# A change to a kernel

A Trainium2 kernel in raw Bass. Each change is traced through the code before it is run; then its result is given, and at the end why.

## The inputs

From the reference program:

~~~python
D_MODEL = 1024
BATCH = 1
SEQ = 128
DEPTH = 2
DEC_BATCH = 1
DEC_SEQ = 256
PAST_LEN = 128
GRID_W = 64
N_ATTN_LAYERS = (DEPTH + 1) // 2
N_FOURIER_LAYERS = DEPTH // 2
HEAD_DIM = 64
ATTN_WIDTH = D_MODEL // 2
N_HEADS = ATTN_WIDTH // HEAD_DIM
N_KV_HEADS = N_HEADS // 4
KV_GROUPS = N_HEADS // N_KV_HEADS
KV_WIDTH = N_KV_HEADS * HEAD_DIM
WINDOW = 128
Q_BLOCK = 128
POOL_WINDOWS = (2, 4, 8, 16)
POOL_GROUPS = len(POOL_WINDOWS)
POOL_WIDTH = D_MODEL // 2
POOL_GROUP_DIM = POOL_WIDTH // POOL_GROUPS
MIX_IN_A = ATTN_WIDTH + 2 * KV_WIDTH + POOL_WIDTH
MIX_OUT_A = ATTN_WIDTH + POOL_WIDTH
FOURIER_GROUPS = 4
FOURIER_WIDTH = D_MODEL
FOURIER_GROUP_DIM = FOURIER_WIDTH // FOURIER_GROUPS
N_EXPERT_GROUPS = 4
EXPERTS_PER_GROUP = 4
N_EXPERTS = N_EXPERT_GROUPS * EXPERTS_PER_GROUP
TOP_K = 2
D_EXPERT = D_MODEL // 2
ROPE_THETA = 10000.0
EPS = 1e-6
NEG = -1e30
kernel_name = "hybrid_dit_window_pool_fourier_hmoe_step"
~~~

The reference program's inputs, by name, type and shape:

~~~text
x_prompt: float32 [1, 128, 1024]
x_sample: float32 [1, 256, 1024]
cache_k: float32 [1, 1, 128, 2, 64]
cache_v: float32 [1, 1, 128, 2, 64]
c: float32 [1, 1024]
c_ctx: float32 [1024]
ada_w: float32 [2, 1024, 6144]
ada_b: float32 [2, 6144]
norm_mix: float32 [2, 1024]
norm_ffn: float32 [2, 1024]
a_w_in: float32 [1, 1024, 1280]
a_q_norm: float32 [1, 64]
a_k_norm: float32 [1, 64]
a_sink: float32 [1, 8]
pool_w: float32 [1, 4, 128, 128]
pool_scale: float32 [1, 512]
a_w_out: float32 [1, 1024, 1024]
f_w_in: float32 [1, 1024, 1024]
f_w_out: float32 [1, 1024, 1024]
router_g_w: float32 [2, 1024, 4]
router_g_b: float32 [2, 4]
router_e_w: float32 [2, 1024, 16]
router_e_b: float32 [2, 16]
moe_w1: float32 [2, 16, 1024, 512]
moe_w3: float32 [2, 16, 1024, 512]
moe_w2: float32 [2, 16, 512, 1024]
~~~

## The kernel

This version passes the check below. Parts that the changes do not touch are left out, as marked.

~~~python
from contextlib import ExitStack
import concourse.bass as bass
from concourse import mybir
import numpy as np
F32 = mybir.dt.float32
F32R = mybir.dt.float32r
BF16 = mybir.dt.bfloat16
I32 = mybir.dt.int32
ALU = mybir.AluOpType
ACT = mybir.ActivationFunctionType
AX = mybir.AxisListType
P = 128
D = 1024
KT = D // P
L = 2
# ... lines 16 to 18 left out
NT = TOK // P
# ... lines 20 to 30 left out
NE = 16
NG = 4
EPG = 4
DE = 512
FC = DE // P
FG = 4
FD = D // FG
HALF = 512
BLK = 64
PAIRS = 2 * TOK
NPAIR = NE // 2
# ... lines 42 to 44 left out
END_PARTS = [(0, HALF), (HALF, HALF + HALF // 2), (HALF + HALF // 2, D)]
# ... lines 46 to 51 left out
NS = 7
SLOT = KT * HALF
# ... lines 54 to 84 left out
    half, nf = HD // 2, HD // 4
# ... lines 86 to 144 left out
class Turns:
# ... lines 146 to 148 left out
        self.last = {}
        self.of = {}
    def fill(self, key, who, bank=None, whole=True):
# ... lines 152 to 154 left out
        before = None
        if bank in self.last:
            _, _, who0, k0, _ = self.of[self.last[bank]]
            assert k0 is not None
            before = (who0, k0)
        self.of[key] = [bank, None, who, None, before]
        self.last[bank] = key
# ... lines 162 to 177 left out
        self.last = {}
def plan():
# ... lines 180 to 195 left out
    def norm(s, *tiles, step=t.add):
        for t_ in tiles:
            for q in range(2):
                step(("norm", s, t_, q), "dve" if q else "act")
    def project(l):
        for hh in range(2):
# ... lines 202 to 289 left out
    def values(i, half, between=None):
# ... lines 291 to 346 left out
def build(nc, x_prompt, x_sample, cache_k, cache_v, ada_w,
# ... lines 348 to 363 left out
    N_WIN = [1, 5, 6]
# ... lines 365 to 377 left out
    with ctx:
# ... lines 379 to 390 left out
        def sem(name):
            return ctx.enter_context(nc.semaphore(name))
        ring = sb("ring", [P, NS, SLOT])
# ... lines 394 to 400 left out
        before_bf, ones_bf = (sb(f"{k}_bf", [P, P], BF16)[:, :] for k in ("before", "ones"))
# ... lines 402 to 461 left out
        aT = zone(FC * 2 * BLK).rearrange("p (k s) -> p k s", k=FC)
# ... lines 463 to 469 left out
        h_low = sb_over("h_low", [P, NT, D], F32R, "h")
        high_in = NT * QUAD
        assert high_in + 2 * D + HIGH_SPLIT <= N_ATT
        h_high = [sb_over(f"h_high{t}", [P, D], F32R, "special", high_in + t * D) for t in range(2)]
        h_high.append(sb_over("h_high2", [P, HIGH_SPLIT], F32R, "special", high_in + 2 * D))
        h_high.append(sb_over("h_high3", [P, D - HIGH_SPLIT], F32R, "Z", high_at))
# ... lines 476 to 480 left out
        def high_pieces(t, hh):
            cuts = [HALF * hh, HALF * (hh + 1)]
            if t == NT - 1 and cuts[0] < HIGH_SPLIT < cuts[1]:
                cuts.insert(1, HIGH_SPLIT)
            return list(zip(cuts[:-1], cuts[1:]))
        assert start["ckT_in"] == start["pool_ws"] + 4 * NPG * P and start["cv"] == start["ckT_in"] + 4 * KVW
        Sel = sb_over("Sel", [P, NT, QUAD], F32R, "pool_ws")
        scratch = special[:, 0:D]
# ... lines 489 to 521 left out
        ys = sb_over("ys", [P, 2, D], F32R, "T")
        Cs = sb_over("Cs", [P, 2, TOK], F32R, "T", 2 * D)
        wg = sb_over("wg", [P, D], F32, "T", D)
# ... lines 525 to 535 left out
        banks = [ctx.enter_context(nc.psum_tensor(f"bank{i}", [P, HALF], F32)) for i in range(8)]
        psA, psH = banks[0:2]
        psX, psD, psK = banks[2:4], banks[4:6], banks[6:8]
        psB = [*psK, *psX, psH, psK[0]]
        psB_end = [*psK, psX[1], psH, psX[0], *psD, *psK]
        end_banks = [*psD, psA]
        arrived = [sem(f"arrived{i}") for i in range(NS)]
        arrived_late = [sem(f"arrived_late{i}") for i in range(NS)]
        small_in = sem("small_in")
        params_in = sem("params_in")
        x_in = [sem(f"x_in{t}") for t in range(NT)]
        special_in = sem("special_in")
        full = sem("full")
        act_emptied = sem("act_emptied")
        dve_emptied = sem("dve_emptied")
        emptied = {"act": act_emptied, "dve": dve_emptied}
# ... lines 552 to 571 left out
        x_ready = sem("x_ready")
# ... lines 573 to 578 left out
        out_done = sem("out_done")
        kv_out_done = sem("kv_out_done")
        steps = ("sel_ready",
# ... lines 582 to 585 left out
                 "up_full",
# ... lines 587 to 597 left out
                 "back_out")
        pairs = [{k: sem(f"{k}_{l}") for k in steps} for l in range(L)]
        overs = [{k: sem(f"over_{k}_{l}") for k in steps + ("weights", "done")} for l in range(L)]
        block = ctx.enter_context(nc.Block())
        def expert_item(n):
# ... lines 603 to 610 stand in the diff
                if m < 4:
                    return pairs[l]["up_full" if half else "up_half"], 2 * p + m // 2 + 1
                return pairs[l]["down_full"], 2 * p + half + 1 + (p == NPAIR - 1 and half)
            for m in range(len(ADA)):
                if ada_at(m) == n:
                    return full, turn[("ada", m)][1]
            for c, m in enumerate(N_WIN):
                if m == n:
                    return full, turn[("z", c, NT - 1)][1]
            for first, keys in ((N_WOUT, [("out", 0, c, NT - 1) for c in range(2)]),
                                (N_FIN, [("uT", 4 * c + 3) for c in range(2)]),
                                (N_FOUT, [("out", 1, c, NT - 1) for c in range(2)])):
                if first <= n < first + len(keys):
                    return full, turn[keys[n - first]][1]
        def read_turn(n):
            return turn[("gate", n, 1) if ADA[n][1] in GATE_CHUNKS else ("adaT", n)]
        def stage_bank(key, e):
            bank, n, who, k, before = turn[key]
            taken[who] += 1
            assert k == taken[who], "an engine empties its banks in the plan's order"
            e.wait_ge(full, n)
            return banks[bank]
        taken = {"act": 0, "dve": 0}
        loads = {small_in: 0, params_in: 0}
# ... lines 635 to 640 stand in the diff
                if n >= NS:
                    sp.wait_ge(*last_use(n - NS))
                sp.dma_start(ring[:, n % NS, 0:src.shape[1]], src).then_inc(arrived[n % NS], 16)
            def parameters():
                for l in range(L):
                    small_load(sp, router_w[:, l, :, 0:NG], router_g_w[l].rearrange("(k p) n -> p k n", p=P), params_in)
                    small_load(sp, router_w[:, l, :, NG:NG + NE], router_e_w[l].rearrange("(k p) n -> p k n", p=P), params_in)
                    small_load(sp, router_b[0:NG, l:l + 1], router_g_b[l:l + 1, :].rearrange("a n -> n a"), params_in)
                    small_load(sp, router_b[NG:NG + NE, l:l + 1], router_e_b[l:l + 1, :].rearrange("a n -> n a"), params_in)
                small_load(sp, sink_in[:, :], a_sink[0:1, :].to_broadcast([P, NH]), params_in)
                small_load(sp, qk_gain[:, 0, :], a_q_norm[0:1, :].to_broadcast([P, HD]), params_in)
                small_load(sp, qk_gain[:, 1, :], a_k_norm[0:1, :].to_broadcast([P, HD]), params_in)
                small_load(sp, pool_ws[:, :, :], pool_w[0].rearrange("g c d -> c g d"), params_in)
                small_load(sp, ckT_in[:, :], cache_k[0, 0].rearrange("s h d -> s (h d)"), params_in)
                small_load(sp, cv[:, :], cache_v[0, 0].rearrange("s h d -> s (h d)"), params_in)
                sp.dma_start(special[:, 0:N_ATT], att_const).then_inc(special_in, 16)
            small_load(sp, rows[:, :], row_in[0:N_ROWS, :], small_in)
            small_load(sp, brows[:, :], row_in[N_ROWS:N_ROWS + N_BROWS, :], small_in)
            small_load(sp, cst[:, :], const, small_in)
            def z_part(j):
                w = KT * W_IN_COLS[0] // 4
                landed = z_weights[j] if j < 3 else arrived[N_WIN[0]]
                sp.dma_start(ring[:, N_WIN[0], w * j:w * (j + 1)], w_in_items[0][:, w * j:w * (j + 1)]).then_inc(landed, 16)
            sp.dma_start(ring[:, 0, 0:SLOT // 2], before0[0][:, 0:SLOT // 2]).then_inc(ada_first, 16)
            sp.dma_start(ring[:, 0, SLOT // 2:], before0[0][:, SLOT // 2:]).then_inc(arrived[0], 16)
            z_part(0)
            for t in range(1, NT):
                sp.dma_start(x[:, t, :], x_sample[0, (t - 1) * P:t * P, :]).then_inc(x_in[t], 16)
            for j in range(1, 4):
                weights(j + 1, before0[j + 1])
                z_part(j)
            for n, src in enumerate(before0):
                if n > 4:
                    weights(n, src)
                if n == NS - 1:
                    sp.wait_ge(zeroed, 1)
                    parameters()
            for l in range(L):
                n0, s, o = n_exp[l], pairs[l], overs[l]
# ... lines 680 to 691 stand in the diff
                        expert(2 * p + u, 6 * p + k, w)
                sp.wait_ge(plan_ready, l + 1)
                blocks = sp.value_load(plan_i[0:1, NOV:NOV + 1], min_val=0, max_val=NOV)
                with sp.If(blocks > 0):
                    with sp.Fori(0, NOV) as j:
                        with sp.If(j < blocks):
                            sp.wait_ge(s["down_full"], 2 * (NPAIR - 1))
                            sp.wait_ge(o["done"], j + 1)
                            ex = sp.value_load(plan_i[0:1, bass.ds(j, 1)], min_val=0, max_val=NE - 1)
                            for m, w in enumerate((moe_w1, moe_w3, moe_w2)):
                                sp.dma_start(ring[:, m, :], w[l, bass.ds(ex, 1), :, :].rearrange("a p n -> p (a n)"))\
# ... lines 703 to 715 stand in the diff
            gp.memset(router_w[:, :, :, :], 0.0)
            gp.memset(router_b[:, :], 0.0)
            gp.memset(cond[:, :, :], 0.0).then_inc(zeroed, 1)
            gp.wait_ge(kv_out_ready, 1)
# ... lines 720 to 722 left out
        def _(act):
# ... lines 724 to 726 left out
            def rms(s, t):
                if s == 0:
                    act.wait_ge(x_in[t], 16)
                else:
                    act.wait_ge(x_ready, NT * (s - 1) + t + 1)
                act.activation(h[:, t, :], x[:, t, :], ACT.Square, accum_out=stat[:, 0, t:t + 1])
                act.drain()
                act.activation(stat[:, 1, t:t + 1], stat[:, 0, t:t + 1], ACT.Sqrt, scale=1.0 / D, bias=con("eps"))\
# ... lines 735 to 740 left out
            def ada_read(n):
                l, cc = ADA[n]
                if cc in GATE_CHUNKS:
                    s = 2 * l + (cc >= 10)
                    if s > 0:
                        act.wait_ge(x_ready, NT * s)
                    for k in range(2):
                        b = stage_bank(("gate", n, k), act)
                        emptied_inc(act.activation(gate_b[:, k, HALF * (cc % 2):HALF * (cc % 2 + 1)], b[:, :], ACT.Copy))
            def ada(n0, n1):
                for n in range(n0, n1):
                    ada_product(n)
                    if n > n0:
                        ada_read(n - 1)
                ada_read(n1 - 1)
            def affine(s, t):
                l, f = s // 2, s % 2
                act.wait_ge(affine_ready, 4 * (s + 1))
                b = stage_bank(("norm", s, t, 0), act)
# ... lines 760 to 764 left out
            def first_affine(j, t):
                key = ("norm", 0, t, j // 2)
# ... lines 767 to 874 left out
            def moe(l):
                def silu(s, p):
                    act.wait_ge(s["up_full"], 2 * p + 1)
# ... lines 878 to 883 left out
                def hidden_cols(s, p):
                    act.wait_ge(s["mid_full"], p + 1)
                    act.activation(aT, psA[:, :].rearrange("p (k s) -> p k s", k=FC), ACT.Copy).then_inc(s["act_cols"], 1)
# ... lines 887 to 890 left out
                def pair(s, p, b):
                    silu(s, p)
                    comb_copy(s, p, b, 2 * BLK)
                    hidden_cols(s, p)
                s, o = pairs[l], overs[l]
# ... lines 896 to 899 left out
                for p in range(NPAIR - 1):
                    pair(s, p, p % 2)
                    down_high(s, p, 2 * BLK)
                act.wait_ge(plan_ready, l + 1)
                blocks = act.value_load(plan_i[0:1, NOV:NOV + 1], min_val=0, max_val=NOV)
                with act.If(blocks > 0):
                    with act.Fori(0, NOV) as j:
                        with act.If(j < blocks):
                            act.wait_ge(o["up_full"], 2 * j + 1)
                            act.activation(sil, psA[:, :], ACT.Silu).then_inc(o["silu_out"], 1)
                            comb_copy(o, j, 0, BLK)
                            hidden_cols(o, j)
                            down_high(o, j, BLK)
                pair(s, NPAIR - 1, 1)
                down_high(s, NPAIR - 1, 2 * BLK, END_PARTS)
            for l in range(L):
# ... lines 916 to 957 left out
                ada_product(n + 1)
                ada_read(n)
                ada_read(n + 1)
                moe(l)
# ... lines 962 to 967 stand in the diff
                dve.drain()
            def emptied_inc(ins):
                ins.then_inc(dve_emptied, 1)
            def bc(ap, *shape):
                return ap.to_broadcast([P, *shape])
            def norm(s, t):
                dve.wait_ge(rms_ready, NT * s + t + 1)
                dve.reciprocal(stat[:, 0, t:t + 1], stat[:, 1, t:t + 1])
                settle()
                dve.tensor_scalar(h[:, t, :], x[:, t, :], stat[:, 0, t:t + 1], None, ALU.mult).then_inc(normed, 1)
            def affine(s, t):
                l, f = s // 2, s % 2
                b = stage_bank(("norm", s, t, 1), dve)
# ... lines 981 to 986 left out
            def first_affine(j, t):
                key = ("norm", 0, t, j // 2)
# ... lines 989 to 1014 left out
            def ada(n0, n1):
                for n in range(n0, n1):
                    ada_read(n)
            def low_part(l, i):
                for hh in range(2):
                    dve.wait_ge(h_high_out, 2 * NT * l + 2 * i + hh + 1)
                    b = stage_bank(("tokens", l, i, hh), dve)
                    for a, e in high_pieces(i, hh):
                        last = dve.tensor_tensor(h_low[:, i, a:e], b[:, a - HALF * hh:e - HALF * hh], high(i, a, e), ALU.subtract)
                    emptied_inc(last)
            def gated_add(l):
                dve.wait_ge(act_emptied, turn[("gate", MIX_GATE[l] + 1, 1)][3])
                for hh in range(2):
                    for i in range(NT):
                        b = stage_bank(("out", l, hh, i), dve)
                        cs = slice(HALF * hh, HALF * (hh + 1))
                        n = NT * hh + i
                        gated = scratch[:, HALF * (n % 2):HALF * (n % 2 + 1)]
                        emptied_inc(dve.tensor_tensor(gated, b[:, :], gate_b[:, min(i, 1), cs], ALU.mult))
                        settle()
                        last = dve.tensor_tensor(x[:, i, cs], x[:, i, cs], gated, ALU.add)
                        if hh == 1:
                            last.then_inc(x_ready, 1)
# ... lines 1038 to 1162 left out
            def moe(l):
# ... lines 1164 to 1168 left out
                def hidden(s, p):
                    dve.wait_ge(s["silu_out"], p + 1)
                    dve.wait_ge(s["up_full"], 2 * p + 2)
# ... lines 1172 to 1192 left out
                def add_back(s, p, out):
                    for n in range(2 * NT):
                        dve.wait_ge(s["back_full"], p * (2 * NT) + (n + 1))
                        a = x[:, n // 2, HALF * (n % 2):HALF * (n % 2 + 1)]
                        dve.tensor_tensor(a, a, out[n][:, :], ALU.add).then_inc(s["back_out"], 1)
                    settle()
                def last_back(n, i):
                    a, e = END_PARTS[n]
                    j = NT * n + i
                    dve.wait_ge(s["back_full"], (NPAIR - 1) * 2 * NT + j + 1)
                    dve.tensor_tensor(x[:, i, a:e], x[:, i, a:e], psB_end[j][:, 0:e - a], ALU.add)\
                       .then_inc(s["back_out"], 1)
                def end_part(op, n):
                    op(s, NPAIR - 1, 2 * BLK, n, *END_PARTS[n])
                def pair(s, p, b):
                    q, half = p // 2, p % 2
                    if 0 < p < NPAIR - 1:
                        down_parts(s, p - 1, 2 * BLK)
# ... lines 1211 to 1220 left out
                    weights_and_gates(s, p, b, 2 * BLK)
# ... lines 1222 to 1224 left out
                s, o = pairs[l], overs[l]
                dve.sem_inc(o["done"], 1)
                dve.wait_ge(s["gathered"], 4)
                dve.wait_ge(act_emptied, turn[("gate", LAST_GATE[l] + 1, 1)][3])
                for p in range(NPAIR - 1):
                    pair(s, p, p % 2)
                down_parts(s, NPAIR - 2, 2 * BLK)
                dve.wait_ge(plan_ready, l + 1)
                blocks = dve.value_load(plan_i[0:1, NOV:NOV + 1], min_val=0, max_val=NOV)
                with dve.If(blocks > 0):
                    add_back(o, 0, 3 * psK)
                    with dve.Fori(0, NOV) as j:
                        with dve.If(j < blocks):
                            one_hot(o, BLK)
                            settle()
                            weighted(o, BLK)
                            dve.wait_ge(o["gathered"], j + 1)
                            dve.tensor_copy(xT[:, 0, :, 0:BLK], psX[0][:, :].rearrange("p (k s) -> p k s", k=KT))\
                               .then_inc(o["x_cols"], 1)
                            dve.wait_ge(o["silu_out"], j + 1)
                            dve.wait_ge(o["up_full"], 2 * j + 2)
                            dve.tensor_tensor(a_s, sil, psH[:, :], ALU.mult).then_inc(o["prod_out"], 1)
                            weights_and_gates(o, j, 0, BLK)
                            down_parts(o, j, BLK)
                            add_back(o, j + 1, 3 * psK)
                            dve.drain().then_inc(o["done"], 1)
                    dve.memset(Cs[:, 0, :].bitcast(F32), 0.0)
                dve.drain().then_inc(sums_ready, 1)
                pair(s, NPAIR - 1, 1)
# ... lines 1254 to 1260 left out
                end_part(gated_part, 2)
                last_back(0, 2)
                end_part(low_part_of, 2)
                for i in range(NT):
# ... lines 1265 to 1274 stand in the diff
            dve.tensor_copy(ones_bf, con("ones"))
            dve.memset(Ms[:, NT, :], 0.0)
            b = stage_bank("rows", dve)
            dve.wait_ge(zeroed, 1)
            dve.tensor_copy(colv[:, :], b[:, 0:N_ROWS])
            dve.tensor_copy(bcol[:, :], b[:, P:P + N_BROWS])
            for k, r in enumerate((R_CCTX, R_C)):
                last = dve.tensor_copy(cond[:, :, k], b[:, 2 * P + r:2 * P + r + KT])
            emptied_inc(last)
            norm(0, 0)
            ada_read(0)
            first_affine(0, 0)
            norm(0, 1)
            norm(0, 2)
# ... lines 1289 to 1293 left out
            for cc in range(len(W_IN_COLS)):
                for i in range(NT):
                    if turn[("z", cc, i)][2] == "dve":
                        b = stage_bank(("z", cc, i), dve)
                        w, a = W_IN_COLS[cc], sum(W_IN_COLS[:cc])
# ... lines 1299 to 1426 left out
        def _(pe):
            def begin(key):
                bank, n, who, k, before = turn[key]
                if before is not None:
                    pe.wait_ge(emptied[before[0]], before[1])
# ... lines 1432 to 1435 left out
            def item(n, w=HALF):
                pe.wait_ge(arrived[n % NS], 16 * (n // NS + 1))
# ... lines 1438 to 1480 left out
            def norm(s, *tiles):
                for t in tiles:
                    pe.wait_ge(normed, NT * s + t + 1)
                    for q in range(2):
                        b = begin(("norm", s, t, q))
                        for k in range(4):
                            j = 4 * q + k
                            last = pe.transpose(b[:, k * P:(k + 1) * P], h[:, t, j * P:(j + 1) * P], ident)
                        last.then_inc(full, 1)
# ... lines 1490 to 1521 left out
            def route(l):
                pe.wait_ge(params_in, loads[params_in])
                logits = begin(("logits", l))
                for t in range(NT):
# ... lines 1526 to 1528 left out
                    for k in range(KT):
                        q = k % 4
                        cs = slice(t * P, (t + 1) * P)
                        last = pe.matmul(logits[32 * q:32 * q + 32, cs], router_w[:, l, k, :], T[:, k, cs],
                                         start=(k < 4), stop=(k >= 4), skip_group_check=True)
# ... lines 1534 to 1547 left out
                pe.matmul(b[:, 0:(NT + 1) * NE], before_bf, Ms.rearrange("p t e -> p (t e)"),
                          start=True, stop=False, skip_group_check=True)
                for t in range(NT):
                    later = NT - t
                    last = pe.matmul(b[:, (t + 1) * NE:(NT + 1) * NE], ones_bf,
                                     Ms[:, t, :].unsqueeze(1).to_broadcast([P, later, NE]),
                                     start=False, stop=(t == NT - 1), skip_group_check=True)
# ... lines 1555 to 1557 left out
            def moe(l):
                s, o = pairs[l], overs[l]
                n0 = n_exp[l]
                for who, k in of_gather[l]:
                    pe.wait_ge(emptied[who], k)
                def first_gather():
                    for t in range(NT):
                        pe.wait_ge(s["sel_ready"], t + 1)
                        for part in range(2):
                            if (t, part) == (NT - 1, 1):
                                pe.wait_ge(dve_emptied, turn[("tokens", l, NT - 1, 1)][3])
                            for k in range(2):
                                rows_ = (high(t, k * P, (k + 1) * P), h_low[:, t, k * P:(k + 1) * P])[part]
                                last = pe.matmul(psX[0][:, k * QUAD:(k + 1) * QUAD], rows_, Sel[:, t, 0:QUAD],
                                                 start=(t + part + k == 0), stop=(t == NT - 1 and part == 1),
                                                 skip_group_check=True)
                    last.then_inc(s["gathered"], 1)
                def gather(s, out, k0, k1, w):
                    for k in range(k0, k1):
                        for t in range(NT):
                            for part in range(2):
                                rows_ = (high(t, k * P, (k + 1) * P), h_low[:, t, k * P:(k + 1) * P])[part]
                                last = pe.matmul(out[:, (k - k0) * w:(k - k0 + 1) * w], rows_, Sel[:, t, 0:w],
                                                 start=(t == 0 and part == 0), stop=(t == NT - 1 and part == 1))
# ... lines 1582 to 1589 left out
                def up_part(out, b, s0, ws, k0, k1):
                    for k in range(k0, k1):
                        for u, w in enumerate(ws):
                            last = pe.matmul(out[BLK * u:BLK * (u + 1), :], xT[:, b, k, s0 + BLK * u:s0 + BLK * (u + 1)],
                                             w[:, k, :], start=(k == 0), stop=(k == KT - 1), skip_group_check=True)
                    return last
                def middle(s):
                    for k in range(FC):
                        last = pe.transpose(psA[:, k * P:(k + 1) * P], a_s[:, k * P:(k + 1) * P], ident)
                    last.then_inc(s["mid_full"], 1)
                def combine_rows(s, s0, w):
# ... lines 1601 to 1611 stand in the diff
                        last = pe.matmul(bank[:, 0:e - a], Cs[0:w, b, t * P:(t + 1) * P], ys[0:w, part, a:e],
                                         start=(part == 0), stop=(part == 1))
                    last.then_inc(s["back_full"], 1)
                def back(s, n, b, w, bank):
                    hh = n % 2
                    back_columns(s, n // 2, HALF * hh, HALF * (hh + 1), b, w, bank)
                def pair(p):
# ... lines 1619 to 1636 stand in the diff
                            pe.wait_ge(s["x_cols"], 4)
                            up_part(out, q % 2, s0, weights(k), KT - 2, KT).then_inc(s["up_full"], 1)
                        else:
                            up_part(out, q % 2, s0, weights(k), KT // 2, KT).then_inc(s["up_full"], 1)
                    def backs(n0, n1):
                        for n in range(n0, n1):
# ... lines 1643 to 1647 left out
                            if n == 2 and not late:
# ... lines 1649 to 1651 left out
                            if n == 5:
                                pe.wait_ge(s["back_out"], added + 1)
                            back(s, n, 1 - b, 2 * BLK, psB[n])
# ... lines 1655 to 1658 left out
                    s0 = 2 * BLK * half
# ... lines 1660 to 1662 left out
                    if p >= 2:
                        pe.wait_ge(s["back_out"], added)
                    combine_rows(s, s0, 2 * BLK)
                    if not late:
# ... lines 1667 to 1670 left out
                    if not late and not first:
                        gather_step(4 * (q + 1) + 2 * half + 1)
                    if not first:
                        backs(0, 2)
                    pe.wait_ge(s["prod_out"], p + 1)
                    middle(s)
                    if first:
                        gather_step(4 * (q + 1) + 2 * half + 1)
                    else:
# ... lines 1680 to 1686 stand in the diff
                            j = NT * n + t
                            if j > 6:
                                pe.wait_ge(s["back_out"], (NPAIR - 1) * 2 * NT + j - 6)
                            back_columns(s, t, *END_PARTS[n], 1, 2 * BLK, psB_end[j])
                    arrive(4, 0)
# ... lines 1692 to 1698 stand in the diff
                        done.then_inc(s["down_full"], 1)
                        return
                    pe.wait_ge(s["comb_out"], NPAIR)
                    for k in range(FC):
                        done = down(k, 1, ws, *END_PARTS[1])
                    done.then_inc(s["down_full"], 1)
                    pe.wait_ge(s["back_out"], (NPAIR - 1) * 2 * NT)
# ... lines 1706 to 1711 stand in the diff
                    last_backs(2)
                first_gather()
                for n in range(1, 4):
                    gather_step(n)
                pe.wait_ge(act_emptied, marks[l]["act"])
                pe.wait_ge(dve_emptied, marks[l]["dve"])
                for p in range(NPAIR - 1):
# ... lines 1719 to 1721 left out
                with pe.If(blocks > 0):
                    pe.wait_ge(s["comb_out"], NPAIR - 1)
                    pe.wait_ge(s["down_out"], 2 * (NPAIR - 1))
                    pe.wait_ge(s["back_out"], (NPAIR - 2) * 2 * NT)
                    pe.wait_ge(s["act_cols"], NPAIR - 1)
                    for n in range(2 * NT):
                        if n >= 2:
                            pe.wait_ge(o["back_out"], n - 1)
                        back(o, n, 0, 2 * BLK, psK[n % 2])
                    with pe.Fori(0, NOV) as j:
                        with pe.If(j < blocks):
                            pe.wait_ge(o["sel_ready"], j * NT + NT)
# ... lines 1734 to 1740 stand in the diff
                            pe.wait_ge(o["prod_out"], j + 1)
                            middle(o)
                            combine_rows(o, 0, BLK)
# ... lines 1744 to 1750 stand in the diff
                            for n in range(2 * NT):
                                pe.wait_ge(o["back_out"], j * (2 * NT) + (2 * NT + n - 1))
                                back(o, n, 0, BLK, psK[n % 2])
                pair(NPAIR - 1)
            pe.wait_ge(zeros_ready, 1)
            for _ in range(3):
                pe.matmul(banks[7][:, :], zeros[:, 0:P], zeros[:, P:P + HALF], start=True, stop=True)
# ... lines 1758 to 1764 left out
            for _ in range(2):
                pe.matmul(banks[7][:, 0:HALF // 2], zeros[:, 0:P], zeros[:, P:P + HALF // 2], start=True, stop=True)
            def norm_part(i, q):
                pe.wait_ge(normed, i + 1)
                b = begin(("norm", 0, i, q))
# ... lines 1770 to 1772 left out
            def z_part(j, i):
                if j < 3:
                    pe.wait_ge(z_weights[j], 16)
                    w = ring[:, N_WIN[0], :].rearrange("p (k n) -> p k n", k=KT)
                else:
                    w = item(N_WIN[0], W_IN_COLS[0])
# ... lines 1779 to 1787 left out
            def keep_warm(n, w=HALF):
# ... lines 1789 to 1792 left out
            keep_warm(1, HALF // 2)
# ... lines 1794 to 1813 left out
            for cc in range(1, len(W_IN_COLS)):
                wd = W_IN_COLS[cc]
                w = item(N_WIN[cc], wd)
# ... lines 1817 to 1830 left out
            for g in range(NPG):
                b = begin(("pool", g))
                cs = slice(U0 + g * P, U0 + (g + 1) * P)
# ... lines 1834 to 1947 left out
            for g in range(FG):
                done_by(("uT", 2 * g))
                for i in range(NT):
                    b = begin(("v", i, g))
                    sums, differences = (uT[:, 2 * g + n, i * P:(i + 1) * P] for n in range(2))
                    pe.matmul(b[:, 0:FH + 1], sums, four("sums"), start=True, stop=False, skip_group_check=True)
                    pe.matmul(b[:, 1 + FH // 2:1 + FH], differences, four("odd"), start=False, stop=True, skip_group_check=True)
# ... lines 1955 to 1957 left out
            def along_tokens(out, g, a, e, part):
                pe.matmul(out[:, 0:SEQ], v[:, 0, g, a:e], four("time_ctx")[:, part * SEQ:(part + 1) * SEQ],
                          start=True, stop=True, skip_group_check=True)
                for q in range(2):
                    last = pe.matmul(out[:, SEQ:TOK], v[:, 1 + q, g, a:e], tl[:, q, part, :],
                                     start=(q == 0), stop=(q == 1), skip_group_check=True)
# ... lines 1964 to 1974 left out
NAMES = ["x_prompt", "x_sample", "cache_k", "cache_v", "c", "c_ctx", "ada_w", "ada_b", "norm_mix",
         "norm_ffn", "a_w_in", "a_q_norm", "a_k_norm", "a_sink", "pool_w", "pool_scale", "a_w_out",
         "f_w_in", "f_w_out", "router_g_w", "router_g_b", "router_e_w", "router_e_b", "moe_w1",
         "moe_w3", "moe_w2"]
def kernel(**inputs):
# ... lines 1980 to 1985 left out
    heads = arrays["a_w_out"][:, 0:AW].reshape(1, NKV, NH // NKV, HD, D).transpose(0, 2, 1, 3, 4)
    arrays["a_w_out"] = np.concatenate([heads.reshape(1, AW, D), arrays["a_w_out"][:, AW:]], 1)
    arrays["f_w_in"] = np.ascontiguousarray(arrays["f_w_in"][:, :, slot_order(FEATURE_SLOTS)])
    arrays["f_w_out"] = np.ascontiguousarray(arrays["f_w_out"][:, slot_order(FREQ_SLOTS), :])
    def by_partition(w, widths):
        k = w.shape[-2] // P
        out, at = [], 0
        for n in widths:
            b = w[..., at:at + n].reshape(*w.shape[:-2], k, P, n)
            out.append(np.ascontiguousarray(np.swapaxes(b, -3, -2)).reshape(*w.shape[:-2], P, k * n))
            at += n
        return out
    w = arrays["ada_w"].reshape(L, D, 2, 3, KT, P)
    turned = np.stack([w[:, :, :, 0], w[:, :, :, 1]], -2).reshape(L, D, 2, 2 * D)
    arrays["ada_w"] = np.concatenate([turned, w[:, :, :, 2].reshape(L, D, 2, D)], -1).reshape(L, D, 6 * D)
    arrays["ada_w"] = np.stack(by_partition(arrays["ada_w"], [HALF] * ADA_C), 1)
# ... lines 2002 to 2008 stand in the diff
    for name, columns in (("const", constant_columns()), ("att_const", attention_columns()),
                          ("four_const", fourier_columns())):
        arrays[name] = np.concatenate([np.asarray(v, np.float32) for v in columns.values()], 1)
    for name, a in arrays.items():
        args.append(nc.dram_tensor(f"in_{name}", a.shape, F32, kind="ExternalInput").ap())
    outs = {"y_prompt": (1, SEQ, D), "y_sample": (1, DEC, D),
            "new_cache_k": (1, 1, SEQ, NKV, HD), "new_cache_v": (1, 1, SEQ, NKV, HD)}
    for name, shape in outs.items():
        args.append(nc.dram_tensor(name, shape, F32, kind="ExternalOutput").ap())
    build(nc, *args)
    got = run_bass_kernel_spmd(nc, [{f"in_{k}": a for k, a in arrays.items()}], core_ids=[0]).results[0]
    return tuple(got[name] for name in outs)
~~~

## The check

Each version is built for the chip and then run in the instruction-level simulator with its race detector on. The run must end, and the outputs must be finite and agree with the reference within bounds. A version can fail by a data race, a semaphore race, a deadlock, NaN or inf, wrong values, a read of memory that it has not written, or a refusal by the build. The simulator fills memory that was never written with NaN and refuses most reads of bytes that still belong to an earlier tile.

## Change 1, to the kernel above

~~~diff
--- before.py
+++ after.py
@@ -603,8 +603,12 @@
             for l in range(L):
                 if 0 <= n - n_exp[l] < 3 * NE:
                     return l, (n - n_exp[l]) // 6, (n - n_exp[l]) % 6
-        def late_count(n):
-            return 16 * sum(expert_item(i) is not None for i in range(n % NS, n + 1, NS))
+        def late_parts(n):
+            item = expert_item(n)
+            return 0 if item is None else 2 if item[1] == NPAIR - 1 and item[2] >= 2 else 1
+        def late_count(n, part=None):
+            before = sum(late_parts(i) for i in range(n % NS, n, NS))
+            return 16 * (before + (late_parts(n) if part is None else part))
         def last_use(n, half=1):
             if expert_item(n):
                 l, p, m = expert_item(n)
@@ -635,6 +639,10 @@
         def small_load(e, dst, src, which):
             loads[which] += 16
             e.dma_start(dst, src).then_inc(which, 16)
+        def store_tokens(e, i, a, b, backs):
+            e.wait_ge(pairs[L - 1]["back_out"], (NPAIR - 1) * 2 * NT + backs)
+            dst = y_prompt[0] if i == 0 else y_sample[0, (i - 1) * P:i * P, :]
+            e.dma_start(dst[:, a:b], x[:, i, a:b]).then_inc(out_done, 16)
         @block.sync
         def _(sp):
             def weights(n, src):
@@ -680,12 +688,14 @@
                 if l == 1:
                     for n, src in enumerate(before1):
                         weights(N_MIX1 + n, src)
+                def expert_words(e, k, w, half, a, b):
+                    n = n0 + k
+                    sp.wait_ge(*last_use(n - NS, half))
+                    landed = (arrived, arrived_late)[half][n % NS]
+                    sp.dma_start(ring[:, n % NS, a:b], w[l, e, :, a:b]).then_inc(landed, 16)
                 def expert(e, k, w):
-                    n = n0 + k
-                    for half, landed in enumerate((arrived, arrived_late)):
-                        sp.wait_ge(*last_use(n - NS, half))
-                        cs = slice(SLOT // 2 * half, SLOT // 2 * (half + 1))
-                        sp.dma_start(ring[:, n % NS, cs], w[l, e, :, cs]).then_inc(landed[n % NS], 16)
+                    for half in range(2):
+                        expert_words(e, k, w, half, SLOT // 2 * half, SLOT // 2 * (half + 1))
                 items = [(0, moe_w1), (1, moe_w1), (0, moe_w3), (1, moe_w3), (0, moe_w2), (1, moe_w2)]
                 for p in range(NPAIR - 1):
                     for k, (u, w) in enumerate(items):
@@ -703,13 +713,20 @@
                                   .then_inc(o["weights"], 16)
                 sp.wait_ge(o["done"], blocks + 1)
                 p = NPAIR - 1
-                for k, (u, w) in enumerate(items):
-                    expert(2 * p + u, 6 * p + k, w)
+                for m in (0, 2, 4):
+                    late = late_parts(n0 + 6 * p + m)
+                    cuts = [(0, 0, SLOT // 2)]
+                    for part in range(late):
+                        n = SLOT // 2 // late
+                        cuts.append((1, SLOT // 2 + n * part, SLOT // 2 + n * (part + 1)))
+                    for half, a, b in cuts:
+                        for u in range(2):
+                            expert_words(2 * p + u, 6 * p + m + u, items[m][1], half, a, b)
             for i in range(NT):
-                sp.wait_ge(x_ready, 3 * NT + i + 1)
-                dst = y_prompt[0] if i == 0 else y_sample[0, (i - 1) * P:i * P, :]
-                sp.dma_start(dst, x[:, i, :]).then_inc(out_done, 16)
-            sp.wait_ge(out_done, 16 * NT)
+                store_tokens(sp, i, 0, HALF, i + 1)
+            for i in (0, 2):
+                store_tokens(sp, i, HALF, D, 2 * NT + i + 1)
+            sp.wait_ge(out_done, 16 * 2 * NT)
             sp.wait_ge(kv_out_done, 32)
         @block.gpsimd
         def _(gp):
@@ -962,6 +979,7 @@
                 if l == 0:
                     act.wait_ge(sums_ready, 1)
                     act.dma_start(special[:, 0:N_FOUR], four_const).then_inc(special_in, 16)
+            store_tokens(act, 1, HALF, D, 2 * NT + 2)
         @block.vector
         def _(dve):
             def settle():
@@ -1265,10 +1283,11 @@
                     last_back(1, i)
                 for i in range(NT):
                     last_back(2, i)
-                    settle()
-                    dve.sem_inc(x_ready, 1)
-                    if l == 0 and i > 0:
-                        norm(2, i - 1)
+                    if l == 0:
+                        settle()
+                        dve.sem_inc(x_ready, 1)
+                        if i > 0:
+                            norm(2, i - 1)
             dve.memset(zeros, 0.0).then_inc(zeros_ready, 1)
             dve.wait_ge(small_in, loads[small_in])
             dve.tensor_copy(before_bf, con("before"))
@@ -1601,11 +1620,17 @@
                     for t in range(NT):
                         last = pe.transpose(psK[0][0:w, t * P:(t + 1) * P], CT[:, t, s0:s0 + w], ident)
                     last.then_inc(s["comb_full"], 1)
+                def down_columns(w2, k, a, e):
+                    if (a, e) == (HALF, D):
+                        return w2[:, FC * a:FC * e].rearrange("p (c k n) -> p c k n", c=2, k=FC)[:, :, k, :]
+                    return w2[:, FC * a:FC * e].rearrange("p (k n) -> p k n", k=FC)[:, k, :]
                 def down(k, n, ws, a, e):
-                    hh = a // HALF
                     for u, w2 in enumerate(ws):
-                        last = pe.matmul(end_banks[n][BLK * u:BLK * (u + 1), 0:e - a], aT[:, k, BLK * u:BLK * (u + 1)],
-                                         w2[:, FC * hh + k, a - HALF * hh:e - HALF * hh], start=(k == 0), stop=(k == FC - 1), skip_group_check=True)
+                        out = end_banks[n][BLK * u:BLK * (u + 1), 0:e - a]
+                        if (a, e) == (HALF, D):
+                            out = out.rearrange("p (c n) -> p c n", c=2)
+                        last = pe.matmul(out, aT[:, k, BLK * u:BLK * (u + 1)],
+                                         down_columns(w2, k, a, e), start=(k == 0), stop=(k == FC - 1), skip_group_check=True)
                     return last
                 def back_columns(s, t, a, e, b, w, bank):
                     for part in range(2):
@@ -1619,18 +1644,25 @@
                     q, half, b = p // 2, p % 2, p % 2
                     first, last, late = p == 0, p == NPAIR - 1, p >= NPAIR - 2
                     added = (p - 1) * (2 * NT)
-                    def arrive(k, half):
+                    def arrive(k, half, part=None):
                         for n in (n0 + 6 * p + k, n0 + 6 * p + k + 1):
                             if half:
-                                pe.wait_ge(arrived_late[n % NS], late_count(n))
+                                pe.wait_ge(arrived_late[n % NS], late_count(n, part))
                             else:
                                 pe.wait_ge(arrived[n % NS], 16 * (n // NS + 1))
+                    def slots(k):
+                        return [ring[:, n % NS, :] for n in (n0 + 6 * p + k, n0 + 6 * p + k + 1)]
                     def weights(k):
-                        return [ring[:, n % NS, :].rearrange("p (k n) -> p k n", k=KT)
-                                for n in (n0 + 6 * p + k, n0 + 6 * p + k + 1)]
+                        return [w.rearrange("p (k n) -> p k n", k=KT) for w in slots(k)]
                     def up(out, k):
                         arrive(k, 0)
                         up_part(out, q % 2, s0, weights(k), 0, KT // 2).then_inc(s["up_half"], 1)
+                        if last and k == 2:
+                            arrive(k, 1, 1)
+                            up_part(out, q % 2, s0, weights(k), KT // 2, KT - 2)
+                            arrive(k, 1)
+                            up_part(out, q % 2, s0, weights(k), KT - 2, KT).then_inc(s["up_full"], 1)
+                            return
                         arrive(k, 1)
                         if first and k == 0:
                             up_part(out, q % 2, s0, weights(k), KT // 2, KT - 2)
@@ -1680,7 +1712,7 @@
                         backs(2, 2 * NT)
                         pe.wait_ge(s["gated_out"], 2 * p)
                     pe.wait_ge(s["act_cols"], p + 1)
-                    ws = weights(4)
+                    ws = slots(4)
                     def last_backs(n):
                         pe.wait_ge(s["down_out"], 2 * p + n + 1)
                         for t in range(NT):
@@ -1692,7 +1724,7 @@
                     for k in range(FC):
                         done = down(k, 0, ws, 0, HALF)
                     done.then_inc(s["down_full"], 1)
-                    arrive(4, 1)
+                    arrive(4, 1, 1 if last else None)
                     if not last:
                         for k in range(FC):
                             done = down(k, 1, ws, HALF, D)
@@ -1706,6 +1738,8 @@
                     for k in range(FC):
                         if k == FC // 2:
                             last_backs(0)
+                        if k == 0:
+                            arrive(4, 1)
                         done = down(k, 2, ws, *END_PARTS[2])
                     done.then_inc(s["down_full"], 1)
                     last_backs(1)
@@ -1734,7 +1768,7 @@
                             gather(o, psX[0], 0, KT, BLK)
                             pe.wait_ge(o["x_cols"], j + 1)
                             pe.wait_ge(o["weights"], j * 48 + 48)
-                            ow = [ring[:, m, :].rearrange("p (k n) -> p k n", k=KT) for m in range(3)]
+                            ow = [ring[:, m, :].rearrange("p (k n) -> p k n", k=KT) for m in range(2)]
                             up_part(psA, 0, 0, ow[0:1], 0, KT).then_inc(o["up_full"], 1)
                             up_part(psH, 0, 0, ow[1:2], 0, KT).then_inc(o["up_full"], 1)
                             pe.wait_ge(o["weighted"], j + 1)
@@ -1744,7 +1778,7 @@
                             pe.wait_ge(o["act_cols"], j + 1)
                             for hh in range(2):
                                 for k in range(FC):
-                                    done = down(k, hh, ow[2:], HALF * hh, HALF * (hh + 1))
+                                    done = down(k, hh, [ring[:, 2, :]], HALF * hh, HALF * (hh + 1))
                                 done.then_inc(o["down_full"], 1)
                             pe.wait_ge(o["comb_out"], j + 1)
                             pe.wait_ge(o["down_out"], 2 * j + 2)
@@ -2002,7 +2036,7 @@
     arrays["a_w_in"] = np.concatenate(by_partition(arrays["a_w_in"][0], W_IN_COLS), 1)
     for name in ("a_w_out", "f_w_in", "f_w_out"):
         arrays[name] = np.stack(by_partition(arrays[name][0], [HALF, HALF]))
-    for name, widths in (("moe_w1", [DE]), ("moe_w3", [DE]), ("moe_w2", [HALF, HALF])):
+    for name, widths in (("moe_w1", [DE]), ("moe_w3", [DE]), ("moe_w2", [e - a for a, e in END_PARTS])):
         arrays[name] = np.concatenate(by_partition(arrays[name], widths), -1)
     arrays["rows"] = np.concatenate([arrays.pop(name).reshape(-1, P) for name in
                                      ("norm_mix", "norm_ffn", "c_ctx", "c", "pool_scale", "ada_b")])
~~~

### Trace

1. Hunks in order.
- Counting: `late_parts`, and `late_count(n, part)`, for `arrived_late[n % NS]`.
- `store_tokens`: waits on `back_out` of the last layer, DMA from `x`, increments `out_done`.
- SP expert loads: `expert_words`; the last pair's loads are reordered and cut; they touch `ring`, `arrived`, `arrived_late`.
- SP stores: five here, wait `16 * 2 * NT`. ACT gets the sixth store.
- DVE tail: `x_ready` increments only for l == 0.
- PE `down_columns`/`down`: new w2 layout, split output view of `end_banks`.
- PE `arrive`, `slots`, `weights`, `up`: partial wait for the last pair's k == 2.
- PE last pair: `ws = slots(4)`, `arrive(4, 1, 1)`, then `arrive(4, 1)` before part 2. Overflow loop: the raw slot is passed to `down`.
- Host: `moe_w2` widths become those of `END_PARTS`.

2. Constants. `h_high` holds t = 0, 1, 2 and 3, the last two being the pieces of token tile NT - 1, so NT = 3 (384 tokens). NPAIR = 8, NS = 7, SLOT = 8 * 512 = 4096, and `END_PARTS` = (0,512), (512,768), (768,1024).

3. w2 layout. The host writes per partition 4*512 = 2048 words, then 4*256 = 1024, then 1024.
- `down_columns(w2, k, 0, 512)` takes words 0:2048 as (k n), n = 512.
- (512, 768) takes 2048:3072 as (k n), n = 256. (768, 1024) takes 3072:4096.
- (512, 1024) takes 2048:4096 as (c k n), c = 2, n = 256; `[:, :, k, :]` is [P, 2, 256], and the output is seen as [64, 2, 256].
Each column lands where it belongs, in one bank of 512 fp32. The overflow call with hh = 0 and 1 hits the first and last forms. Layout closes.

4. Word cuts. For m = 2 and 4, late = 2 and n = 2048 // 2 = 1024, so the cuts are 0:2048, 2048:3072, 3072:4096. For w3 the words 2048:3072 are k = 4, 5 and 3072:4096 are k = 6, 7; `up` runs `KT // 2, KT - 2`, then `KT - 2, KT`. For w2 the cuts are the middle and last `END_PARTS`. For m = 0, late = 1 gives 2048:4096, matching the single `arrive(0, 1)`. The bytes match if each wait proves its own part.

5. Load order and slot reuse. Last-pair items are 42..47 relative to n0; n - NS is 35..40. Item 35 is pair 5, m = 5; items 36..40 are pair 6, m = 0..4. Item 40 asks for `down_full` 13 with half 0 and 14 with half 1. Pair 6 produces 14 on its own from loads already issued. Could the interleaving of u = 0 and u = 1 deadlock? No: every wait names pair 5 or 6. Pair 7 consumes in the order m = 0, 2, 4. Both late parts use `last_use(n - NS, 1)`, which is enough for either range.

6. Totals on `arrived_late`. `before` sums earlier items of the same slot, with 2 for each item cut in two, and `late_count(n)` adds this item's own parts. In layer 1 the layer-0 value of 2 is included in `before`. The totals equal the increments issued, so no hang.

7. Can the partial wait be met by another increment? The producer side, for one u and m = 2:
`sp.wait_ge(*last_use(n - NS, half))`
`sp.dma_start(ring[:, n % NS, a:b], w[l, e, :, a:b]).then_inc(landed, 16)`
runs with a:b = 2048:3072 and then with 3072:4096. `landed` is `arrived_late[n % NS]` both times. The only wait between them is the same `last_use` value, about the old occupant of the slot and already satisfied. Nothing makes SP wait for the first DMA to finish, and nothing ties the second issue to PE's partial wait. Both are in flight on one semaphore.

8. The consumer side. With B = 16 * before, `arrive(2, 1, 1)` waits for B + 16, while two DMAs may raise the semaphore to B + 32. Each 128-partition transfer spreads over 16 SDMA engines, each giving +1 when its share lands. The Trainium skill on DMA says that with two DMAs in flight on one semaphore such an intermediate wait can pass before the earlier has landed, because the later one's engine completions fill the count. For example 15 of the first and 1 of the second give B + 16 with one engine's share of words 2048:3072 missing. PE would then run `up_part(..., KT // 2, KT - 2)` on stale weights.

9. Is there a rescue from queue order? Both DMAs are issued from SP, but that skill page states completion is not FIFO per issuing engine; the strongly ordered increment orders things only within one SDMA engine. A fast engine can finish both its shares while a slow one has finished none. No rescue. The same shape occurs at `arrive(4, 1, 1 if last else None)` for w2 words 2048:3072, in both layers.

10. Is the pattern used elsewhere harmlessly? Slot 0's first halves use `ada_first` and `arrived[0]`; the z parts use `z_weights[j]` and `arrived[N_WIN[0]]`; the two halves of an expert use `arrived` and `arrived_late`. `small_in` and `params_in` are waited for at their totals, and `o["weights"]` at 48 after three loads. Ordinary reuse of `arrived_late` by a later item is gated by `last_use`, which follows PE's full wait. Only the new intermediate waits lack separation.

11. Stores. SP waits for `back_out` 42 + i + 1 for low halves, after `last_back(0, i)`; high halves wait 42 + 6 + i + 1, after `last_back(2, i)`, with `last_back(1, i)` earlier on DVE. The increment is on the writing `tensor_tensor`, and VectorE's queue is strict FIFO, so earlier writes are covered. `out_done` receives 3 + 2 + 1 = 6 increments of 16 = 96, equal to `16 * 2 * NT`, a total wait. Tile 1's high half goes out from ACT only, so no store is doubled.

12. Removed `x_ready` increments. The largest printed reader is `NT * (s - 1) + t + 1` with s = 3, or `NT * s` with s = 3, so at most 9; two mixing layers and layer 0's experts supply 9. The removed `settle()` at l == 1 guarded only that increment; the stores now wait on the writers themselves.

13. `arrive(4, 1)` precedes the first `down(0, 2, ...)`, so the full wait is in time for words 3072:4096. `slots` gives unreshaped [P, 4096] rows, as `down_columns` expects. No other fault appears.

14. Weighing: layouts, totals, slot reuse and stores all close. What stays open is the wait for B + 16 on `arrived_late`, which increments of two unordered DMAs can meet, first at the last pair's w3 load in layer 0. It is present on every schedule as a missing order, so a checker of semaphore waits should name it before any wrong value shows. The forecast is a semaphore race.

Verdict before the run: it fails with a semaphore race (chance of passing: 9 in 100).

### Result

The version failed with a semaphore race.

~~~text
SemaphoreRace: PE (I-5114) waits for semaphore $113 arrived_late6 >= 112, which can be met by SP (I-394) (incremented it to 112) and also by SP (I-398) (incremented it to 128): on hardware the wait may pass after either.
~~~

## Trying a fix

Steps 7 to 9 found it. PE's wait for `arrived_late6 >= 112` counts six earlier items plus one part; SP's I-394 and I-398, likely the two late parts of one item, raise it to 112 and 128 unordered. The second parts of w3 and w2 need separate semaphores.

~~~diff
--- before.py
+++ after.py
@@ -542,4 +542,5 @@
         arrived = [sem(f"arrived{i}") for i in range(NS)]
         arrived_late = [sem(f"arrived_late{i}") for i in range(NS)]
+        arrived_last = {m: sem(f"arrived_last{m}") for m in (2, 4)}
         small_in = sem("small_in")
         params_in = sem("params_in")
@@ -607,7 +608,6 @@
             item = expert_item(n)
             return 0 if item is None else 2 if item[1] == NPAIR - 1 and item[2] >= 2 else 1
-        def late_count(n, part=None):
-            before = sum(late_parts(i) for i in range(n % NS, n, NS))
-            return 16 * (before + (late_parts(n) if part is None else part))
+        def late_count(n):
+            return 16 * sum(expert_item(i) is not None for i in range(n % NS, n + 1, NS))
         def last_use(n, half=1):
             if expert_item(n):
@@ -689,8 +689,8 @@
                     for n, src in enumerate(before1):
                         weights(N_MIX1 + n, src)
-                def expert_words(e, k, w, half, a, b):
+                def expert_words(e, k, w, half, a, b, last_of=0):
                     n = n0 + k
                     sp.wait_ge(*last_use(n - NS, half))
-                    landed = (arrived, arrived_late)[half][n % NS]
+                    landed = arrived_last[last_of] if last_of else (arrived, arrived_late)[half][n % NS]
                     sp.dma_start(ring[:, n % NS, a:b], w[l, e, :, a:b]).then_inc(landed, 16)
                 def expert(e, k, w):
@@ -722,5 +722,5 @@
                     for half, a, b in cuts:
                         for u in range(2):
-                            expert_words(2 * p + u, 6 * p + m + u, items[m][1], half, a, b)
+                            expert_words(2 * p + u, 6 * p + m + u, items[m][1], half, a, b, m if a > SLOT // 2 else 0)
             for i in range(NT):
                 store_tokens(sp, i, 0, HALF, i + 1)
@@ -1645,8 +1645,10 @@
                     first, last, late = p == 0, p == NPAIR - 1, p >= NPAIR - 2
                     added = (p - 1) * (2 * NT)
-                    def arrive(k, half, part=None):
+                    def arrive_last(k):
+                        pe.wait_ge(arrived_last[k], 32 * (l + 1))
+                    def arrive(k, half):
                         for n in (n0 + 6 * p + k, n0 + 6 * p + k + 1):
                             if half:
-                                pe.wait_ge(arrived_late[n % NS], late_count(n, part))
+                                pe.wait_ge(arrived_late[n % NS], late_count(n))
                             else:
                                 pe.wait_ge(arrived[n % NS], 16 * (n // NS + 1))
@@ -1659,7 +1661,7 @@
                         up_part(out, q % 2, s0, weights(k), 0, KT // 2).then_inc(s["up_half"], 1)
                         if last and k == 2:
-                            arrive(k, 1, 1)
+                            arrive(k, 1)
                             up_part(out, q % 2, s0, weights(k), KT // 2, KT - 2)
-                            arrive(k, 1)
+                            arrive_last(k)
                             up_part(out, q % 2, s0, weights(k), KT - 2, KT).then_inc(s["up_full"], 1)
                             return
@@ -1725,5 +1727,5 @@
                         done = down(k, 0, ws, 0, HALF)
                     done.then_inc(s["down_full"], 1)
-                    arrive(4, 1, 1 if last else None)
+                    arrive(4, 1)
                     if not last:
                         for k in range(FC):
@@ -1740,5 +1742,5 @@
                             last_backs(0)
                         if k == 0:
-                            arrive(4, 1)
+                            arrive_last(4)
                         done = down(k, 2, ws, *END_PARTS[2])
                     done.then_inc(s["down_full"], 1)
~~~

Each item now raises `arrived_late` once, and SP reuses a slot only after PE's last use. Each `arrived_last` semaphore gets two DMAs of 16 per layer, and PE waits for the total of both, 32 or 64; layer 1's loads follow layer 0's waits through `last_use`. The cuts and load order stay. The risks are two more semaphores and a fault hidden behind the first, perhaps in the new stores or the split output of `down`. Chance of passing: 86 in 100.

The patched version passed the check.

The pass confirms the new separation. It settles for the check what the forecast feared: the two added semaphores, the stores and the split output of `down`. No hunk was tested alone, and the patched version was not run on a chip. The count bears out "likely the two late parts of one item": an item of layer 0's last pair has six earlier items in its slot, so the seventh and eighth increments, to 112 and 128, are the two late parts of a cut item. Which of the four cut items it is rests on `n_exp`, whose lines are left out. The patch cures the fault. It gives up no cut, only separate semaphores for the two experts' last parts, as PE waits for both anyway.

## Why change 1 failed

A wait for at least a count is safe from an uncounted increment that is ordered after the wait or after the counted increments; here it was ordered after neither. The Trainium skill's DMA page gives the hardware side: a later transfer's early +1s can fill an earlier one's count.

Before the change each expert item raised `arrived_late` once, and `last_use` held the slot's next load that raises `arrived_late` until after PE's wait. On a chip, PE could have read `ring` words of the earlier occupant.

The trace in hindsight. Steps 7 to 9 decided it, and step 8's B is 96 in the reported wait.

Step 7 is false in "The only wait between them is the same `last_use` value". For u = 0 of m = 2, the other expert's wait also stands between: item 38, `up_full` 14, against item 37's 13. It does not order the first transfer's landing.



Step 14's "first at the last pair's w3 load in layer 0" is confirmed for the layer. The w3 part rests on `n_exp`, whose lines are left out. The patched version settles, for the check, the layout, the stores and the `x_ready` count.

To carry over. When a change cuts one DMA load into two and lets the consumer wait for the first part alone, check that the second part increments another semaphore than the one of that wait, or that it is issued only after the consumer's partial wait has passed or after the first part has fully landed.
